# A change to a kernel

A Trainium2 kernel in Tile. Each change is traced through the code before it is run; then its result is given, and at the end why.

## The inputs

From the reference program:

~~~python
D_MODEL = 1024
BATCH = 1
SEQ = 512
DEPTH = 1
MEM_LEN = 256
EPS = 1e-6
MLA_HEADS = 8
Q_LORA = 384
KV_LORA = 256
D_NOPE = 64
D_ROPE = 32
D_QK = D_NOPE + D_ROPE
D_V = 64
MLA_WIDTH = MLA_HEADS * D_V
ROPE_THETA = 10000.0
Q_BLOCK = 128
SSM_GROUPS = 32
SSM_GROUP_CH = 16
SSM_WIDTH = SSM_GROUPS * SSM_GROUP_CH
SSM_STATE = 64
DT_MIN = 1e-3
DT_MAX = 1e-1
X_HEADS = 4
X_HEAD_DIM = 128
X_WIDTH = X_HEADS * X_HEAD_DIM
N_BRANCH = 3
D_FF = 2816
CONV_WIDTH = 3
IN_WIDTH = Q_LORA + KV_LORA + D_ROPE + SSM_WIDTH + X_WIDTH + N_BRANCH * D_MODEL
kernel_name = "hybrid_mla_s5_memxattn_convffn"
~~~

The reference program's inputs, by name, type and shape:

~~~text
x: float32 [1, 512, 1024]
mem: float32 [1, 256, 1024]
positions: int32 [1, 512]
norm_mix_g: float32 [1, 1024]
w_in: float32 [1, 1024, 4768]
q_a_norm_g: float32 [1, 384]
w_q_b: float32 [1, 384, 768]
kv_a_norm_g: float32 [1, 256]
w_kv_b: float32 [1, 256, 1024]
q_norm_g: float32 [1, 96]
k_norm_g: float32 [1, 96]
w_o_mla: float32 [1, 512, 1024]
ssm_lambda_re: float32 [1, 32, 64]
ssm_lambda_im: float32 [1, 32, 64]
ssm_log_dt: float32 [1, 32]
ssm_b_re: float32 [1, 32, 64, 16]
ssm_b_im: float32 [1, 32, 64, 16]
ssm_c_re: float32 [1, 32, 16, 64]
ssm_c_im: float32 [1, 32, 16, 64]
ssm_d: float32 [1, 32, 16]
w_glu: float32 [1, 512, 512]
b_glu: float32 [1, 512]
w_o_ssm: float32 [1, 512, 1024]
mem_norm_g: float32 [1, 1024]
w_mem_kv: float32 [1, 1024, 1024]
xq_norm_g: float32 [1, 128]
xk_norm_g: float32 [1, 128]
w_o_cross: float32 [1, 512, 1024]
b_gate: float32 [1, 3072]
w_out: float32 [1, 1024, 1024]
norm_ffn_g: float32 [1, 1024]
w_up: float32 [1, 1024, 5632]
conv_w: float32 [1, 3, 5632]
conv_b: float32 [1, 5632]
w_down: float32 [1, 2816, 1024]
~~~

## The kernel

This version passes the check below. Parts that the changes do not touch are left out, as marked.

~~~python
from contextlib import ExitStack
import numpy as np
import concourse.bass as bass
import concourse.tile as tile
from concourse import mybir
from concourse._compat import with_exitstack
from concourse.masks import make_identity
F32 = mybir.dt.float32
F32R = mybir.dt.float32r
I32 = mybir.dt.int32
AF = mybir.ActivationFunctionType
ALU = mybir.AluOpType
AX = mybir.AxisListType
D, L, MEM = 1024, 512, 256
KC = D // 128
NT = L // 128
QL, KVL, NOPE, ROPE, DQK, DV, HEADS = 384, 256, 64, 32, 96, 64, 8
SW, XW, XH, XD = 512, 512, 4, 128
DFF = 2816
NFF = DFF // 128
GP = 16
EPS = 1e-6
NK2 = 63
THETA = 10000.0
PV = {}
_o = 0
for _n, _w in (("norm_mix_g", 8), ("q_a_g", 3), ("kv_a_g", 2), ("mem_g", 8), ("b_gate", 24), ("b_glu", 4),
               ("norm_ffn_g", 8), ("conv_w", 132), ("conv_b", 44), ("xq_g", 1), ("xk_g", 1),
               ("q_g", 1), ("k_nope_g", 1), ("inv_freq", 1), ("sign", 1)):
    PV[_n] = _o
    _o += _w
NPV = _o
def _split_bits(v, bits):
    m, e = np.frexp(v)
    return float(np.ldexp(np.floor(m * 2.0 ** bits) / 2.0 ** bits, e))
TWO_PI = 2.0 * np.pi
P1 = _split_bits(TWO_PI, 12)
P2 = _split_bits(TWO_PI - P1, 12)
P3 = float(np.float32(TWO_PI - P1 - P2))
MAGIC = 12582912.0
PI_LO = 3.1415925
@with_exitstack
def hybrid_layer_kernel(ctx, tc, xT, memT, pos, pv, grow, lam, sbc, dcol, wu, wa, wkr, wqb, wkvb, wglu, wxq, wmem,
                        wg, woa, wob, woc, wout, wup, wdn, outT, dbg=None):
    nc = tc.nc
    V, S, P, T = nc.vector, nc.scalar, nc.gpsimd, nc.tensor
    cp = ctx.enter_context(tc.tile_pool(name="const", bufs=1))
    k8p = ctx.enter_context(tc.tile_pool(name="k8", bufs=4))
    k2p = ctx.enter_context(tc.tile_pool(name="k2", bufs=NK2))
    smp = ctx.enter_context(tc.tile_pool(name="sml", bufs=24))
    wrp = ctx.enter_context(tc.tile_pool(name="wr", bufs=3))
    wsp = ctx.enter_context(tc.tile_pool(name="ws", bufs=3))
    psp = ctx.enter_context(tc.tile_pool(name="ps", bufs=1, space=bass.MemoryType.PSUM))
    cnt = [0]
    def nm(b):
        cnt[0] += 1
        return f"{b}_{cnt[0]}"
    def k8(shape, dt=F32, b="k8"):
        return k8p.tile(shape, dt, tag="k8", name=nm(b))
    def k2(shape, dt=F32, b="k2"):
        return k2p.tile(shape, dt, tag="k2", name=nm(b))
    def sml(shape, b="sm"):
        return smp.tile(shape, F32, tag="sml", name=nm(b))
    def sml32(shape, b):
        return smp.tile(shape, F32, tag="s32", name=nm(b), bufs=2)
    def cst(shape, dt=F32, b="c"):
        n = nm(b)
        return cp.tile(shape, dt, tag=n, name=n)
    PSB = {"mm": 3, "sc": 2, "tr": 2, "sm": 1}
    def ps(tag, shape=None):
        return psp.tile(shape or [128, 512], F32, tag=tag, name=nm("ps" + tag), bufs=PSB[tag])
    def tt(out, a, b, op, eng=None):
        (eng or V).tensor_tensor(out, a, b, op=op)
    def mul(out, a, b, eng=None):
        tt(out, a, b, ALU.mult, eng)
    def add(out, a, b, eng=None):
        tt(out, a, b, ALU.add, eng)
    def sub(out, a, b, eng=None):
        tt(out, a, b, ALU.subtract, eng)
    def ts(out, a, s1, s2, o0, o1, eng=None):
        (eng or V).tensor_scalar(out, a, s1, s2, op0=o0, op1=o1)
    def split(hi, lo, src, scale=None):
        if scale is None:
            S.activation(hi, src, AF.Copy)
            sub(lo, src, hi.bitcast(F32))
        else:
            S.activation(hi, src, AF.Copy, scale=scale)
            V.scalar_tensor_tensor(lo, src, scale, hi.bitcast(F32), op0=ALU.mult, op1=ALU.subtract)
    def rsqrt(out, in_, n):
        P.tensor_tensor(out, in_, mhalf[:, :n], op=ALU.pow)
    def bc(ap, shape):
        return ap.to_broadcast(shape)
    def wunit(src, cols):
        r = wrp.tile([128, 1024], F32, tag="wr", name=nm("wr"))
        nc.sync.dma_start(r[:, :cols], src)
        s = wsp.tile([128, 2, 1024], F32R, tag="ws", name=nm("ws"))
        split(s[:, 0, :cols], s[:, 1, :cols], r[:, :cols])
        return s
    def mm3(out, lh, ll, rh, rl, start, stop):
        T.matmul(out, lh, rh, start=start, stop=False)
        T.matmul(out, lh, rl, start=False, stop=False)
        T.matmul(out, ll, rh, start=False, stop=stop)
    pvt = cst([128, NPV], b="pv")
    nc.gpsimd.dma_start(pvt, pv)
    def pc(name, i=0):
        return pvt[:, PV[name] + i:PV[name] + i + 1]
    ones = cst([128, 1], b="ones")
    V.memset(ones, 1.0)
    mhalf = cst([128, 32], b="mhalf")
    V.memset(mhalf, -0.5)
    idt = cst([128, 128], b="idt")
    make_identity(nc, idt)
    idr = cst([128, 128], F32R, b="idr")
    V.tensor_copy(idr, idt)
    mtmp = k2([128, 128], b="mtmp")
    P.memset(mtmp, 0.0)
    P.affine_select(out=mtmp, in_=mtmp, compare_op=ALU.is_ge, fill=-1e30, base=0, pattern=[[-1, 128]],
                    channel_multiplier=1)
    maskr = cst([128, 128], F32R, b="maskr")
    V.tensor_copy(maskr, mtmp)
    xs = [[k2([128, L], F32R, b="xs") for _ in range(KC)] for _ in range(2)]
    acc = k2([128, L], b="accx")
    ups = [ps("mm"), ps("mm"), ps("mm"), ps("sc")]
    us = []
    for kc in range(KC):
        xc = k2([128, L], b="xc")
        nc.sync.dma_start(xc, xT[:, kc])
        if kc % 2 == 0:
            us.append(wunit(wu[:, kc:kc + 2].rearrange("p k n -> p (k n)"), 1024))
        split(xs[0][kc], xs[1][kc], xc, scale=pc("norm_mix_g", kc))
        if kc == 0:
            S.activation(acc, xc, AF.Square)
        else:
            sq = k2([128, L], b="sqx")
            S.activation(sq, xc, AF.Square)
            add(acc, acc, sq, P)
        u = us[kc // 2]
        w = slice((kc % 2) * 512, (kc % 2) * 512 + 512)
        for s in range(4):
            mm3(ups[s], xs[0][kc][:, s::4], xs[1][kc][:, s::4], u[:, 0, w], u[:, 1, w], kc == 0, kc == KC - 1)
    pm = ps("sm")
    for t in range(4):
        T.matmul(pm[:, t:t + 1], acc[:, t * 128:(t + 1) * 128], ones, start=True, stop=True)
        T.matmul(pm[:, 4 + t:5 + t], acc[:, t::4], ones, start=True, stop=True)
    mx = cst([128, 8], b="mx")
    ts(mx, pm[:, :8], 1.0 / D, EPS, ALU.mult, ALU.add)
    rx = cst([128, 8], b="rx")
    rsqrt(rx, mx, 8)
    ex = cst([128, 4], b="ex")
    ts(ex, mx[:, :4], EPS, None, ALU.mult, ALU.bypass)
    def bcast_rows(dst, r):
        pb = ps("mm")
        for t in range(4):
            T.matmul(pb[:, t * 128:(t + 1) * 128], bc(r[:, t:t + 1], [128, 128]), idt, start=True, stop=True)
        V.tensor_copy(dst, pb)
    rB = cp.tile([128, L], F32, tag="rB", name="rB")
    bcast_rows(rB, rx)
    UA = k8([128, GP, 4, 32], b="UA")
    for s in range(4):
        S.activation(UA[:, :, s], ups[s].rearrange("p (g c) -> p g c", c=32), AF.Copy, scale=rx[:, 4 + s:5 + s])
    def reduce_angle(a, k, kh):
        ts(k, a, 1.0 / TWO_PI, MAGIC, ALU.mult, ALU.add)
        ts(k, k, -MAGIC, None, ALU.add, ALU.bypass)
# ... lines 164 to 173 left out
        ts(a, a, PI_LO, -PI_LO, ALU.min, ALU.max)
    def cmul(dr, di, xr, xi, ar, ai, t1, t2, eng):
        mul(t1, xr, ar, eng)
        mul(t2, xi, ai, eng)
        sub(dr, t1, t2, eng)
        mul(t1, xr, ai, eng)
        mul(t2, xi, ar, eng)
        add(di, t1, t2, eng)
    ss = {}
    def ssm_params():
        lm = cst([128, 3, GP], b="lam")
        nc.gpsimd.dma_start(lm, lam)
        dc = cst([32, GP], b="dcol")
        nc.gpsimd.dma_start(dc, dcol)
        lr, li = lm[:, 0], lm[:, 1]
        w = [cst([128, GP], b="sw") for _ in range(15)]
        dt, mag, th, k, kh, sn, cs, ar, ai, er, den, fr, fi, t1, m4 = w
        S.activation(dt, lm[:, 2], AF.Exp)
        mul(mag, lr, dt)
        S.activation(mag, mag, AF.Exp)
        mul(th, li, dt)
        reduce_angle(th, k, kh)
        S.activation(sn, th, AF.Sin)
        S.activation(cs, th, AF.Sin, scale=0.5)
        mul(cs, cs, cs)
        ts(cs, cs, -2.0, 1.0, ALU.mult, ALU.add)
        mul(ar, mag, cs)
        mul(ai, mag, sn)
        ts(er, ar, -1.0, None, ALU.add, ALU.bypass)
        mul(den, lr, lr)
        mul(t1, li, li)
        add(den, den, t1)
        V.reciprocal(den, den)
        mul(fr, er, lr)
        mul(t1, ai, li)
        add(fr, fr, t1)
        mul(fr, fr, den)
        mul(fi, ai, lr)
        mul(t1, er, li)
        sub(fi, fi, t1)
        mul(fi, fi, den)
        mul(m4, mag, mag)
        mul(m4, m4, m4)
        pw = []
        c, sv = cs, sn
        for i in range(8):
            c2, s2 = cst([128, GP], b="pwc"), cst([128, GP], b="pws")
            mul(t1, sv, sv)
            mul(c2, c, c)
            sub(c2, c2, t1)
            mul(t1, c, sv)
            ts(s2, t1, 2.0, None, ALU.mult, ALU.bypass)
            c, sv = c2, s2
            if i >= 1:
                pw.append((c, sv))
        ss.update(ar=ar, ai=ai, fr=fr, fi=fi, m4=m4, dc=dc, pw=pw)
    def gen_ssm():
# ... lines 231 to 235 left out
        t1, t2, cn = bt[:, 4], bt[:, 5], bt[:, 6]
        def b16(x):
            return bc(x.unsqueeze(2), [128, GP, 16])
# ... lines 239 to 243 left out
        t1, t2 = ci, bt[:, 7]
# ... lines 245 to 255 left out
        U = []
        for g in range(4):
            pt = ps("tr", [128, 4, 128])
# ... lines 259 to 262 left out
        yield
        def pad(src, n):
            d = k2([128, 4 * n, 2, 16], b="pad")
            P.memset(d, 0.0)
            for h in range(2):
                S.copy(d[64 * h:64 * h + 64, :, h], src[64 * h:64 * h + 64])
            return d.rearrange("p (g n) h c -> p g n (h c)", n=n)
        yTs = k8([128, 4, L], b="yT")
        ss["y"] = yTs
        for g in range(4):
            gs = slice(4 * g, 4 * g + 4)
            def b3(x, n):
                return bc(x[:, gs].unsqueeze(2), [128, 4, n])
# ... lines 276 to 279 left out
            BT = [k2([128, 4, 128], b="BT") for _ in range(2)]
            for r in range(2):
                pt = ps("tr", [128, 4, 128])
# ... lines 283 to 287 left out
            pk = ps("tr", [128, 4, 128])
# ... lines 289 to 298 left out
            M = k2(sh, b="M")
# ... lines 300 to 303 left out
            E = [k2([128, 4, 128], b="E") for _ in range(2)]
# ... lines 305 to 314 left out
            z = [ps("sc", [128, 4, 128]) for _ in range(2)]
# ... lines 316 to 327 left out
            Y = [a, b]
# ... lines 329 to 333 left out
            X = [k2(zs, b="X") for _ in range(2)]
# ... lines 335 to 345 left out
            py = ps("sc", [128, 4, 128])
            for i in range(4):
                T.matmul(py[:, i], U[g][:, i], M[:, i].rearrange("p t c -> p (t c)"), start=True, stop=False)
                T.matmul(py[:, i], X[0][:, i], Gd[0][:, i].rearrange("p t c -> p (t c)"), start=False, stop=False)
                T.matmul(py[:, i], X[1][:, i], Gd[1][:, i].rearrange("p t c -> p (t c)"), start=False, stop=True)
            yg = k2([128, 4, 4, 32], b="yg")
            S.activation(yg.rearrange("p t g c -> p g t c"), py.rearrange("p g (t c) -> p g t c", c=32),
                         AF.Gelu_apprx_tanh)
            pt = ps("tr")
            for t in range(4):
                T.transpose(pt[:, t * 128:(t + 1) * 128], yg[:, t].rearrange("p g c -> p (g c)"), idt)
            S.copy(yTs[:, g], pt)
            yield
    def dense(w, c0, kn, rhs, out):
        for k in range(kn):
            sl = slice(c0 + k * 128, c0 + k * 128 + 128)
            mm3(out, w[:, 0, sl], w[:, 1, sl], rhs[0][k], rhs[1][k], k == 0, k == kn - 1)
    SB = {}
    def gen_glu():
        ysp = [[k2([128, L], F32R, b="ysp") for _ in range(4)] for _ in range(2)]
        for g in range(4):
            split(ysp[0][g], ysp[1][g], ss["y"][:, g])
        o = [[k2([128, L], F32R, b="ssmo") for _ in range(4)] for _ in range(2)]
        SB["ssm"] = o
        for m2 in range(2):
            u = wunit(wglu[m2], 1024)
            for i in range(2):
                m = 2 * m2 + i
                p = ps("mm")
                dense(u, i * 512, 4, ysp, p)
                sg = k2([128, L], b="sg")
                S.activation(sg, p, AF.Sigmoid, bias=pc("b_glu", m))
                mul(sg, sg, ss["y"][:, m], P)
                split(o[0][m], o[1][m], sg)
            yield
    merged = {}
    def mg(m):
        if m not in merged:
            merged[m] = k2([128, L], b="merged")
        return merged[m]
    def gen_gate(i, sink):
        for m in range(KC):
            p = ps("mm")
            dense(wunit(wg[i * KC + m], 1024), 0, KC, xs, p)
            t = k2([128, L], b="gt")
            mul(t, p, rB)
            o = sink(m)
            S.activation(o, t, AF.Sigmoid, bias=pc("b_gate", i * KC + m))
            yield
    def gen_branch(i, key, w, perm=False, gated=False):
        br = SB[key]
        for m2 in range(4):
            g = {}
            if not gated:
                for j in range(2):
                    m = 2 * m2 + j
                    p = ps("mm")
                    dense(wunit(wg[i * KC + m], 1024), 0, KC, xs, p)
                    t = k2([128, L], b="gt")
                    mul(t, p, rB)
                    S.activation(t, t, AF.Sigmoid, bias=pc("b_gate", i * KC + m))
                    g[m] = t
                    yield
            u = wunit(w[m2], 1024)
            for j in range(2):
                m = 2 * m2 + j
                p = ps("mm")
                dense(u, j * 512, 4, br, p)
                if perm:
                    src = p.rearrange("p (t j) -> p j t", t=4)
                    vw = lambda a: a.rearrange("p (j t) -> p j t", t=4)
                else:
                    src, vw = p, lambda a: a
                if gated:
                    mul(vw(mg(m)), src, vw(mg(m)))
                else:
                    mul(vw(g[m]), src, vw(g[m]))
                    add(mg(m), mg(m), g[m], P)
            yield
    ml = {}
    def gen_stage_a():
        cq = [[k2([128, L], F32R, b="cq") for _ in range(3)] for _ in range(2)]
        ckv = [[k2([128, L], F32R, b="ckv") for _ in range(2)] for _ in range(2)]
        sqb, mcq, mckv, e2 = [cst([128, n], b="st") for n in (20, 4, 4, 4)]
        for m in range(5):
            p = ps("mm")
            dense(wunit(wa[m], 1024), 0, KC, xs, p)
            sq = k2([128, L], b="sq")
            S.activation(sq, p, AF.Square)
            if m < 3:
                split(cq[0][m], cq[1][m], p, scale=pc("q_a_g", m))
            else:
                split(ckv[0][m - 3], ckv[1][m - 3], p, scale=pc("kv_a_g", m - 3))
            pm = ps("sm")
            for t in range(4):
                T.matmul(pm[:, t:t + 1], sq[:, t * 128:(t + 1) * 128], ones, start=True, stop=True)
            V.tensor_copy(sqb[:, 4 * m:4 * m + 4], pm[:, 0:4])
            yield
        ssq = cst([128, 4], b="st")
        V.tensor_reduce(ssq, sqb[:, 0:12].rearrange("p (m t) -> p t m", t=4), axis=AX.X, op=ALU.add)
        V.scalar_tensor_tensor(mcq, ssq, 1.0 / QL, ex, op0=ALU.mult, op1=ALU.add)
        ts(e2, mcq, EPS * DQK, None, ALU.mult, ALU.bypass)
        V.tensor_reduce(ssq, sqb[:, 12:20].rearrange("p (m t) -> p t m", t=4), axis=AX.X, op=ALU.add)
        V.scalar_tensor_tensor(mckv, ssq, 1.0 / KVL, ex, op0=ALU.mult, op1=ALU.add)
        pi = k2([128, L], I32, b="pi")
        nc.gpsimd.dma_start(pi, pos)
        ang, ka, kb = k2([128, L], b="ang"), k2([128, L], b="ka"), k2([128, L], b="kb")
        V.tensor_copy(ang, pi)
        ts(ang, ang, pc("inv_freq"), None, ALU.mult, ALU.bypass)
        reduce_angle(ang, ka, kb)
        tq = k2([128, L], b="tq")
# ... lines 457 to 462 left out
        pt = ps("tr", [128, 4, 128])
# ... lines 464 to 471 left out
        p = ps("mm")
# ... lines 473 to 478 left out
        pt = ps("tr", [128, 4, 128])
# ... lines 480 to 486 left out
        V.tensor_reduce(skr, sqk, axis=AX.X, op=ALU.add)
# ... lines 488 to 493 left out
        mul(ke, ke, ttok)
        Rk = cst([128, 4, 32], b="Rk")
        add(Rk, ke[:, :, 0:32], ke[:, :, 32:64])
        rat, ak, svk, qr = [cst([128, 4], b="st") for _ in range(4)]
        V.reciprocal(rat, mx[:, 0:4])
        mul(rat, rat, mckv)
        mul(ak, rat, skr)
        ts(ak, ak, 1.0 / DQK, None, ALU.mult, ALU.bypass)
        V.scalar_tensor_tensor(ak, mckv, EPS, ak, op0=ALU.mult, op1=ALU.add)
        rsqrt(svk, mckv, 4)
        P.tensor_tensor(qr, rat, phalf[:, :4], op=ALU.pow)
        ml.update(cq=cq, ckv=ckv, e2=e2, ak=ak, svk=svk, qr=qr, Rk=Rk, tq=tq)
        yield
    phalf = cst([128, 4], b="phalf")
    V.memset(phalf, 0.5)
    def softmax(sc, n, scale, width):
        nmx = sml([128, n], b="nmx")
        V.tensor_reduce(nmx, sc, axis=AX.X, op=ALU.max, negate=True)
        nms = sml([128, n], b="nms")
        mul(nms, nmx, scale)
        e = k2([128, n, width], b="e")
        sm = sml([128, n], b="sum")
        for i in range(n):
            S.activation(e[:, i], sc[:, i], AF.Exp, bias=nms[:, i:i + 1], scale=scale[:, i:i + 1],
                         accum_out=sm[:, i:i + 1])
        rc = sml([128, n], b="rc")
        V.reciprocal(rc, sm)
        for i in range(n):
            ts(e[:, i], e[:, i], rc[:, i:i + 1], None, ALU.mult, ALU.bypass)
        return e
    def gen_mla():
        at = [[k2([128, L], F32R, b="at") for _ in range(4)] for _ in range(2)]
        SB["mla"] = at
        cq, ckv, tq = ml["cq"], ml["ckv"], ml["tq"]
        for hp in range(4):
            u = wunit(wkvb[hp], 512)
            kn = k2([128, 4, 128], b="kn")
            vv = [k2([128, 4, 128], F32R, b="vv") for _ in range(2)]
            for t2 in range(2):
                p = ps("mm", [128, 2, 256])
                for ti in range(2):
                    t = 2 * t2 + ti
                    for k in range(2):
                        mm3(p[:, ti], ckv[0][k][:, t * 128:(t + 1) * 128], ckv[1][k][:, t * 128:(t + 1) * 128],
                            u[:, 0, k * 256:k * 256 + 256], u[:, 1, k * 256:k * 256 + 256], k == 0, k == 1)
                S.copy(kn[:, 2 * t2:2 * t2 + 2], p[:, :, 0:128])
                for ti in range(2):
                    t = 2 * t2 + ti
                    split(vv[0][:, t], vv[1][:, t], p[:, ti, 128:256], scale=ml["svk"][:, t:t + 1])
            sq = k2([128, 4, 128], b="sqn")
            mul(sq, kn, kn, P)
            sk = sml([128, 4, 2], b="sk")
            V.tensor_reduce(sk, sq.rearrange("p t (h d) -> p t h d", h=2), axis=AX.X, op=ALU.add)
            mk = sml([128, 4, 2], b="mk")
            V.scalar_tensor_tensor(mk, sk, 1.0 / DQK, bc(ml["ak"].unsqueeze(2), [128, 4, 2]), op0=ALU.mult,
                                   op1=ALU.add)
            nk, nkr = sml([128, 4, 2], b="nk"), sml([128, 4, 2], b="nkr")
            P.tensor_tensor(nk.rearrange("p t h -> p (t h)"), mk.rearrange("p t h -> p (t h)"), mhalf[:, :8],
                            op=ALU.pow)
            mul(nkr, nk, bc(ml["qr"].unsqueeze(2), [128, 4, 2]), P)
            u = wunit(wqb[hp], 768)
            pm = ps("sm")
            qk = []
            for hh in range(2):
                qx = [k2([128, L], F32R, b="qk") for _ in range(4)]
                p = ps("mm")
                dense(u, hh * 384, 3, cq, p)
                sq = k2([128, L], b="sqq")
                S.activation(sq[:96], p[:96], AF.Square)
                for t in range(4):
                    T.matmul(pm[:, hh * 4 + t:hh * 4 + t + 1], sq[:96, t * 128:(t + 1) * 128], ones[:96], start=True,
                             stop=True)
                qf = k2([128, L], b="qf")
                mul(qf, p, tq)
                split(qx[0], qx[1], qf)
                kh = k2([128, 4, 128], b="kh")
                mul(kh[:, :, 0:64], kn[:, :, hh * 64:hh * 64 + 64], bc(nk[:, :, hh:hh + 1], [128, 4, 64]), P)
                for o in (64, 96):
                    mul(kh[:, :, o:o + 32], ml["Rk"], bc(nkr[:, :, hh:hh + 1], [128, 4, 32]), P)
                pt = ps("tr")
                for t in range(4):
                    T.transpose(pt[:, t * 128:(t + 1) * 128], kh[:, t], idt)
                split(qx[2], qx[3], pt)
                qk.append(qx)
                yield
            mq, sc = sml([128, 8], b="mq"), sml([128, 8], b="qsc")
            for hh in range(2):
                add(mq[:, hh * 4:hh * 4 + 4], pm[:, hh * 4:hh * 4 + 4], ml["e2"])
            rsqrt(sc, mq, 8)
            for hh in range(2):
                qh, ql, kh, kl = qk[hh]
                PT = [k8([128, 13, 128], F32R, b="PT") for _ in range(2)]
                for qt in range(4):
                    n = (qt + 1) * 128
                    q = slice(qt * 128, n)
                    p = ps("sc")
                    mm3(p[:, :n], qh[:, q], ql[:, q], kh[:, :n], kl[:, :n], True, False)
                    T.matmul(p[:, qt * 128:n], idr, maskr, start=False, stop=True)
                    e = softmax(p[:, None, :n], 1, sc[:, hh * 4 + qt:hh * 4 + qt + 1], n)
                    pt = ps("tr")
                    for kb in range(qt + 1):
                        T.transpose(pt[:, kb * 128:(kb + 1) * 128], e[:, 0, kb * 128:(kb + 1) * 128], idt)
                    sl = slice(3 * qt, 4 * qt + 1)
                    split(PT[0][:, sl].rearrange("p a b -> p (a b)"), PT[1][:, sl].rearrange("p a b -> p (a b)"),
                          pt[:, :n])
                yield
                po = ps("mm")
                for kb in range(4):
                    sl = slice(4 * kb, 10 + kb, 3)
                    mm3(po[:, kb * 128:], vv[0][:, kb], vv[1][:, kb], PT[0][:, sl], PT[1][:, sl], kb == 0, kb == 3)
                r = slice(hh * 64, hh * 64 + 64)
                split(at[0][hp][r], at[1][hp][r], po[r])
                yield
    xa = {}
    def gen_mem():
        pm = ps("sm")
        am = k2([128, MEM], b="am")
        ms = [[k2([128, 2, MEM], F32R, b="ms") for _ in range(4)] for _ in range(2)]
        for k2_ in range(4):
            mt = k2([128, 2, MEM], b="mt")
            nc.sync.dma_start(mt, memT[:, 2 * k2_:2 * k2_ + 2])
            sqm = k2([128, 2, MEM], b="sqm")
            S.activation(sqm, mt, AF.Square)
            for i in range(2):
                if k2_ + i == 0:
                    P.tensor_copy(am, sqm[:, i])
                else:
                    add(am, am, sqm[:, i], P)
                split(ms[0][k2_][:, i], ms[1][k2_][:, i], mt[:, i], scale=pc("mem_g", 2 * k2_ + i))
        for t in range(2):
            T.matmul(pm[:, t:t + 1], am[:, t * 128:(t + 1) * 128], ones, start=True, stop=True)
        mm_, rm, em = [cst([128, 2], b="st") for _ in range(3)]
        ts(mm_, pm[:, 0:2], 1.0 / D, EPS, ALU.mult, ALU.add)
        rsqrt(rm, mm_, 2)
        ts(em, mm_, EPS * XD, None, ALU.mult, ALU.bypass)
        yield
        kx = [k2([128, XW], b="kx") for _ in range(2)]
        vx = [[k2([128, XW], F32R, b="vx") for _ in range(2)] for _ in range(2)]
        for half in range(2):
            pp = [ps("mm"), ps("mm")]
            for k2_ in range(4):
                u = wunit(wmem[half * 4 + k2_], 1024)
                for i in range(2):
                    k = 2 * k2_ + i
                    w = slice(i * 512, i * 512 + 512)
                    for t in range(2):
                        mm3(pp[t], ms[0][k2_][:, i, t * 128:(t + 1) * 128], ms[1][k2_][:, i, t * 128:(t + 1) * 128],
                            u[:, 0, w], u[:, 1, w], k == 0, k == KC - 1)
                yield
            for t in range(2):
                if half == 0:
                    S.copy(kx[t], pp[t])
                else:
                    split(vx[0][t], vx[1][t], pp[t], scale=rm[:, t:t + 1])
        sk = sml([128, 2, XH], b="skx")
        for t in range(2):
            sq = k2([128, XW], b="sqkx")
            mul(sq, kx[t], kx[t], P)
            V.tensor_reduce(sk[:, t], sq.rearrange("p (h d) -> p h d", h=XH), axis=AX.X, op=ALU.add)
            ts(sk[:, t], sk[:, t], em[:, t:t + 1], None, ALU.add, ALU.bypass)
        nk = sml([128, 2, XH], b="nkx")
        rsqrt(nk.rearrange("p t h -> p (t h)"), sk.rearrange("p t h -> p (t h)"), 8)
        ts(nk, nk, float(np.sqrt(XD)), None, ALU.mult, ALU.bypass)
        for t in range(2):
            kv = kx[t].rearrange("p (h d) -> p h d", h=XH)
            mul(kv, kv, bc(nk[:, t].unsqueeze(2), [128, XH, XD]), P)
        kT = []
        for h2 in range(2):
            pt = ps("tr", [128, 2, MEM])
            for i in range(2):
                for t in range(2):
                    h = 2 * h2 + i
                    T.transpose(pt[:, i, t * 128:(t + 1) * 128], kx[t][:, h * 128:(h + 1) * 128], idt)
            kT.append([k2([128, 2, MEM], F32R, b="kxT") for _ in range(2)])
            split(kT[h2][0], kT[h2][1], pt)
        xa.update(kT=kT, vx=vx)
        yield
    def gen_cross():
        gx = cst([128, 1], b="gx")
        mul(gx, pc("xq_g"), pc("xk_g"))
        ex128 = cst([128, 4], b="ex128")
        ts(ex128, ex, float(XD), None, ALU.mult, ALU.bypass)
        o = [[k2([128, L], F32R, b="xo") for _ in range(XH)] for _ in range(2)]
        SB["cross"] = o
        kT, vx = xa["kT"], xa["vx"]
        for h in range(XH):
            p = ps("mm")
            dense(wunit(wxq[h], 1024), 0, KC, xs, p)
            sq = k2([128, L], b="sqx")
            S.activation(sq, p, AF.Square)
            pm = ps("sm")
            for t in range(4):
                T.matmul(pm[:, t:t + 1], sq[:, t * 128:(t + 1) * 128], ones, start=True, stop=True)
            q = [k2([128, L], F32R, b="xq") for _ in range(2)]
            split(q[0], q[1], p, scale=gx)
            mq, sc = sml([128, 4], b="mqx"), sml([128, 4], b="scx")
            add(mq, pm[:, 0:4], ex128)
            rsqrt(sc, mq, 4)
            yield
            PT = [k8([128, 2, L], F32R, b="PTx") for _ in range(2)]
            kh, kl = kT[h // 2][0][:, h % 2], kT[h // 2][1][:, h % 2]
            for q2 in range(2):
                pscore = ps("sc", [128, 2, MEM])
                for i in range(2):
                    qs = slice((2 * q2 + i) * 128, (2 * q2 + i + 1) * 128)
                    mm3(pscore[:, i], q[0][:, qs], q[1][:, qs], kh, kl, True, True)
                e = softmax(pscore, 2, sc[:, 2 * q2:2 * q2 + 2], MEM)
                pt = ps("tr", [128, 2, 256])
                for mt_ in range(2):
                    for i in range(2):
                        T.transpose(pt[:, mt_, i * 128:(i + 1) * 128], e[:, i, mt_ * 128:(mt_ + 1) * 128], idt)
                split(PT[0][:, :, q2 * 256:(q2 + 1) * 256], PT[1][:, :, q2 * 256:(q2 + 1) * 256], pt)
            yield
            po = ps("mm")
            for mt_ in range(2):
                vs = slice(h * 128, (h + 1) * 128)
                mm3(po, vx[0][mt_][:, vs], vx[1][mt_][:, vs], PT[0][:, mt_], PT[1][:, mt_], mt_ == 0, mt_ == 1)
            split(o[0][h], o[1][h], po)
            yield
    def w_out_ffn():
        ms = [[k2([128, L], F32R, b="mrg") for _ in range(KC)] for _ in range(2)]
        for m in range(KC):
            split(ms[0][m], ms[1][m], mg(m))
        x1, hs = [], [[], []]
        acc2 = k2([128, L], b="acc2")
        for m in range(KC):
            xm = k2([128, L], b="x1")
            nc.sync.dma_start(xm, xT[:, m])
            x1.append(xm)
            p = ps("mm")
            dense(wunit(wout[m], 1024), 0, KC, ms, p)
            add(xm, p, xm)
            for r in range(2):
                hs[r].append(k2([128, L], F32R, b="hs"))
            split(hs[0][m], hs[1][m], xm, scale=pc("norm_ffn_g", m))
            if m == 0:
                S.activation(acc2, xm, AF.Square)
            else:
                sq = k2([128, L], b="sq2")
                S.activation(sq, xm, AF.Square)
                add(acc2, acc2, sq, P)
        pm = ps("sm")
        for t in range(4):
            T.matmul(pm[:, t:t + 1], acc2[:, t * 128:(t + 1) * 128], ones, start=True, stop=True)
        m2, r2 = cst([128, 4], b="st"), cst([128, 4], b="st")
        ts(m2, pm[:, 0:4], 1.0 / D, EPS, ALU.mult, ALU.add)
        rsqrt(r2, m2, 4)
        r2B = cp.tile([128, L], F32, tag="rB", name="r2B")
        bcast_rows(r2B, r2)
        act = [[], []]
        big = [k8([128, 4, L], F32R, b="act") for _ in range(4)]
        for j in range(NFF):
            for r in range(2):
# ... lines 747 to 750 left out
                p = ps("mm")
# ... lines 752 to 762 left out
            mul(y[0], y[0], y[1], P)
            split(act[0][j], act[1][j], y[0])
        for m in range(KC):
            p = ps("mm")
            for k0, kn in ((0, 8), (8, 8), (16, 6)):
                u = wunit(wdn[m, :, k0 * 128:(k0 + kn) * 128], kn * 128)
                for k in range(k0, k0 + kn):
                    sl = slice((k - k0) * 128, (k - k0) * 128 + 128)
                    mm3(p, u[:, 0, sl], u[:, 1, sl], act[0][k], act[1][k], k == 0, k == NFF - 1)
            o = k2([128, L], b="o")
            add(o, p, x1[m])
            nc.sync.dma_start(outT[m], o)
    def adv(g, n=1):
        for _ in range(n):
            if next(g, "end") == "end":
                return False
        return True
    def run(g):
        while adv(g):
            pass
    def chain(*gs):
        for g in gs:
            yield from g
    def weave(*pairs):
        live = list(pairs)
        while live:
            live = [(g, n) for g, n in live if adv(g, n)]
    ssm_params()
    weave((gen_ssm(), 1), (chain(gen_gate(1, mg), gen_mem()), 1))
    weave((gen_cross(), 1), (chain(gen_glu(), gen_branch(1, "ssm", wob, perm=True, gated=True), gen_stage_a()), 1))
    ma, fl = gen_mla(), gen_branch(2, "cross", woc)
    while adv(ma, 2):
        adv(fl)
    run(fl)
    run(gen_branch(0, "mla", woa))
    w_out_ffn()
def _pack(w):
    k, m = w.shape
    return np.ascontiguousarray(
        w.reshape(k // 128, 128, m // 128, 128).transpose(2, 1, 0, 3).reshape(m // 128, 128, k))
def _pairs(p):
    n, q, k = p.shape
    return np.ascontiguousarray(p.reshape(n // 2, 2, q, k).transpose(0, 2, 1, 3).reshape(n // 2, q, 2 * k))
def _rows(w):
    k, n = w.shape
    return np.ascontiguousarray(w.reshape(k // 128, 128, n).transpose(1, 0, 2))
def _cols(v):
    return np.asarray(v).reshape(-1, 128).T
def _layout(inp):
    a = {k: np.asarray(v) for k, v in inp.items()}
# ... lines 813 to 822 left out
    freq = np.concatenate([np.zeros(64, f), inv, inv, inv, inv])
    sign = np.concatenate([np.ones(96, f), -np.ones(16, f), np.ones(16, f)])
    cols = [_cols(w["norm_mix_g"]), _cols(w["q_a_norm_g"]), _cols(w["kv_a_norm_g"]), _cols(w["mem_norm_g"]),
            _cols(w["b_gate"]), _cols(w["b_glu"]), _cols(w["norm_ffn_g"]), _cols(w["conv_w"].reshape(-1)),
# ... lines 827 to 831 left out
    def gpn(v):
        return v.reshape(GP, 2 * 64).T
# ... lines 834 to 863 left out
def kernel(**inputs):
# ... lines 865 to 868 left out
    args = [nc.dram_tensor(k, v.shape, mybir.dt.from_np(v.dtype), kind="ExternalInput").ap()
            for k, v in arrays.items()]
    args.append(nc.dram_tensor("out_0_dram", (KC, 128, L), F32, kind="ExternalOutput").ap())
# ... lines 872 to 877 left out
~~~

## The check

Each version is built for the chip and then run in the instruction-level simulator with its race detector on. The run must end, and the outputs must be finite and agree with the reference within bounds. A version can fail by a data race, a semaphore race, a deadlock, NaN or inf, wrong values, a read of memory that it has not written, or a refusal by the build. The simulator fills memory that was never written with NaN and refuses most reads of bytes that still belong to an earlier tile. Tile gives a tile its slot at its first write; tiles of one tag take their slots in the order in which the code first writes them, while other ready work may be reordered; a deadlock over slots is found when the kernel is built.

## Change 1, to the kernel above

~~~diff
--- before.py
+++ after.py
@@ -20,7 +20,7 @@
 NFF = DFF // 128
 GP = 16
 EPS = 1e-6
-NK2 = 63
+NK2 = 67
 THETA = 10000.0
 PV = {}
 _o = 0
@@ -49,7 +49,7 @@
     k2p = ctx.enter_context(tc.tile_pool(name="k2", bufs=NK2))
     smp = ctx.enter_context(tc.tile_pool(name="sml", bufs=24))
     wrp = ctx.enter_context(tc.tile_pool(name="wr", bufs=3))
-    wsp = ctx.enter_context(tc.tile_pool(name="ws", bufs=3))
+    wsp = ctx.enter_context(tc.tile_pool(name="ws", bufs=2))
     psp = ctx.enter_context(tc.tile_pool(name="ps", bufs=1, space=bass.MemoryType.PSUM))
     cnt = [0]
     def nm(b):
@@ -66,7 +66,7 @@
     def cst(shape, dt=F32, b="c"):
         n = nm(b)
         return cp.tile(shape, dt, tag=n, name=n)
-    PSB = {"mm": 3, "sc": 2, "tr": 2, "sm": 1}
+    PSB = {"mm": 2, "sc": 3, "tr": 2, "sm": 1}
     def ps(tag, shape=None):
         return psp.tile(shape or [128, 512], F32, tag=tag, name=nm("ps" + tag), bufs=PSB[tag])
     def tt(out, a, b, op, eng=None):
@@ -120,7 +120,7 @@
     V.tensor_copy(maskr, mtmp)
     xs = [[k2([128, L], F32R, b="xs") for _ in range(KC)] for _ in range(2)]
     acc = k2([128, L], b="accx")
-    ups = [ps("mm"), ps("mm"), ps("mm"), ps("sc")]
+    ups = [ps("mm"), ps("mm"), ps("sc"), ps("sc")]
     us = []
     for kc in range(KC):
         xc = k2([128, L], b="xc")
@@ -374,15 +374,22 @@
                 p = ps("mm")
                 dense(u, i * 512, 4, ysp, p)
                 sg = k2([128, L], b="sg")
-                S.activation(sg, p, AF.Sigmoid, bias=pc("b_glu", m))
-                mul(sg, sg, ss["y"][:, m], P)
-                split(o[0][m], o[1][m], sg)
+                gate(sg, p, hb("b_glu", m))
+                V.scalar_tensor_tensor(sg, sg, 1.0, ss["y"][:, m], op0=ALU.add, op1=ALU.mult)
+                split(o[0][m], o[1][m], sg, scale=0.5)
             yield
     merged = {}
     def mg(m):
         if m not in merged:
             merged[m] = k2([128, L], b="merged")
         return merged[m]
+    hbias = cst([128, 28], b="hbias")
+    ts(hbias, pvt[:, PV["b_gate"]:PV["b_gate"] + 28], 0.5, None, ALU.mult, ALU.bypass)
+    def hb(name, m):
+        o = PV[name] - PV["b_gate"] + m
+        return hbias[:, o:o + 1]
+    def gate(out, in_, bias):
+        S.activation(out, in_, AF.Tanh, scale=0.5, bias=bias)
     def gen_gate(i, sink):
         for m in range(KC):
             p = ps("mm")
@@ -390,7 +397,7 @@
             t = k2([128, L], b="gt")
             mul(t, p, rB)
             o = sink(m)
-            S.activation(o, t, AF.Sigmoid, bias=pc("b_gate", i * KC + m))
+            gate(o, t, hb("b_gate", i * KC + m))
             yield
     def gen_branch(i, key, w, perm=False, gated=False):
         br = SB[key]
@@ -403,7 +410,7 @@
                     dense(wunit(wg[i * KC + m], 1024), 0, KC, xs, p)
                     t = k2([128, L], b="gt")
                     mul(t, p, rB)
-                    S.activation(t, t, AF.Sigmoid, bias=pc("b_gate", i * KC + m))
+                    gate(t, t, hb("b_gate", i * KC + m))
                     g[m] = t
                     yield
             u = wunit(w[m2], 1024)
@@ -416,10 +423,9 @@
                     vw = lambda a: a.rearrange("p (j t) -> p j t", t=4)
                 else:
                     src, vw = p, lambda a: a
-                if gated:
-                    mul(vw(mg(m)), src, vw(mg(m)))
-                else:
-                    mul(vw(g[m]), src, vw(g[m]))
+                o = vw(mg(m) if gated else g[m])
+                V.scalar_tensor_tensor(o, o, 1.0, src, op0=ALU.add, op1=ALU.mult)
+                if not gated:
                     add(mg(m), mg(m), g[m], P)
             yield
     ml = {}
@@ -521,88 +527,99 @@
         for i in range(n):
             ts(e[:, i], e[:, i], rc[:, i:i + 1], None, ALU.mult, ALU.bypass)
         return e
-    def gen_mla():
-        at = [[k2([128, L], F32R, b="at") for _ in range(4)] for _ in range(2)]
-        SB["mla"] = at
+    def mla_project(hp):
         cq, ckv, tq = ml["cq"], ml["ckv"], ml["tq"]
-        for hp in range(4):
-            u = wunit(wkvb[hp], 512)
-            kn = k2([128, 4, 128], b="kn")
-            vv = [k2([128, 4, 128], F32R, b="vv") for _ in range(2)]
-            for t2 in range(2):
-                p = ps("mm", [128, 2, 256])
-                for ti in range(2):
-                    t = 2 * t2 + ti
-                    for k in range(2):
-                        mm3(p[:, ti], ckv[0][k][:, t * 128:(t + 1) * 128], ckv[1][k][:, t * 128:(t + 1) * 128],
-                            u[:, 0, k * 256:k * 256 + 256], u[:, 1, k * 256:k * 256 + 256], k == 0, k == 1)
-                S.copy(kn[:, 2 * t2:2 * t2 + 2], p[:, :, 0:128])
-                for ti in range(2):
-                    t = 2 * t2 + ti
-                    split(vv[0][:, t], vv[1][:, t], p[:, ti, 128:256], scale=ml["svk"][:, t:t + 1])
-            sq = k2([128, 4, 128], b="sqn")
-            mul(sq, kn, kn, P)
-            sk = sml([128, 4, 2], b="sk")
-            V.tensor_reduce(sk, sq.rearrange("p t (h d) -> p t h d", h=2), axis=AX.X, op=ALU.add)
-            mk = sml([128, 4, 2], b="mk")
-            V.scalar_tensor_tensor(mk, sk, 1.0 / DQK, bc(ml["ak"].unsqueeze(2), [128, 4, 2]), op0=ALU.mult,
-                                   op1=ALU.add)
-            nk, nkr = sml([128, 4, 2], b="nk"), sml([128, 4, 2], b="nkr")
-            P.tensor_tensor(nk.rearrange("p t h -> p (t h)"), mk.rearrange("p t h -> p (t h)"), mhalf[:, :8],
-                            op=ALU.pow)
-            mul(nkr, nk, bc(ml["qr"].unsqueeze(2), [128, 4, 2]), P)
-            u = wunit(wqb[hp], 768)
+        u = wunit(wkvb[hp], 512)
+        kn = k2([128, 4, 128], b="kn")
+        vv = [k2([128, 4, 128], F32R, b="vv") for _ in range(2)]
+        for t2 in range(2):
+            p = ps("mm", [128, 2, 256])
+            for ti in range(2):
+                t = 2 * t2 + ti
+                for k in range(2):
+                    mm3(p[:, ti], ckv[0][k][:, t * 128:(t + 1) * 128], ckv[1][k][:, t * 128:(t + 1) * 128],
+                        u[:, 0, k * 256:k * 256 + 256], u[:, 1, k * 256:k * 256 + 256], k == 0, k == 1)
+            S.copy(kn[:, 2 * t2:2 * t2 + 2], p[:, :, 0:128])
+            for ti in range(2):
+                t = 2 * t2 + ti
+                split(vv[0][:, t], vv[1][:, t], p[:, ti, 128:256], scale=ml["svk"][:, t:t + 1])
+        sq = k2([128, 4, 128], b="sqn")
+        mul(sq, kn, kn, P)
+        sk, mk, nk, nkr = [sml([128, 4, 2], b="nk") for _ in range(4)]
+        V.tensor_reduce(sk, sq.rearrange("p t (h d) -> p t h d", h=2), axis=AX.X, op=ALU.add)
+        V.scalar_tensor_tensor(mk, sk, 1.0 / DQK, bc(ml["ak"].unsqueeze(2), [128, 4, 2]), op0=ALU.mult, op1=ALU.add)
+        rsqrt(nk.rearrange("p t h -> p (t h)"), mk.rearrange("p t h -> p (t h)"), 8)
+        mul(nkr, nk, bc(ml["qr"].unsqueeze(2), [128, 4, 2]), P)
+        yield
+        u = wunit(wqb[hp], 768)
+        mq, sc = sml([128, 8], b="mq"), sml([128, 8], b="qsc")
+        qk = []
+        for hh in range(2):
+            qx = [k2([128, L], F32R, b="qk") for _ in range(4)]
+            p = ps("mm")
+            dense(u, hh * 384, 3, cq, p)
+            sq = k2([128, L], b="sqq")
+            S.activation(sq[:96], p[:96], AF.Square)
             pm = ps("sm")
-            qk = []
-            for hh in range(2):
-                qx = [k2([128, L], F32R, b="qk") for _ in range(4)]
-                p = ps("mm")
-                dense(u, hh * 384, 3, cq, p)
-                sq = k2([128, L], b="sqq")
-                S.activation(sq[:96], p[:96], AF.Square)
-                for t in range(4):
-                    T.matmul(pm[:, hh * 4 + t:hh * 4 + t + 1], sq[:96, t * 128:(t + 1) * 128], ones[:96], start=True,
-                             stop=True)
-                qf = k2([128, L], b="qf")
-                mul(qf, p, tq)
-                split(qx[0], qx[1], qf)
-                kh = k2([128, 4, 128], b="kh")
-                mul(kh[:, :, 0:64], kn[:, :, hh * 64:hh * 64 + 64], bc(nk[:, :, hh:hh + 1], [128, 4, 64]), P)
-                for o in (64, 96):
-                    mul(kh[:, :, o:o + 32], ml["Rk"], bc(nkr[:, :, hh:hh + 1], [128, 4, 32]), P)
-                pt = ps("tr")
-                for t in range(4):
-                    T.transpose(pt[:, t * 128:(t + 1) * 128], kh[:, t], idt)
-                split(qx[2], qx[3], pt)
-                qk.append(qx)
-                yield
-            mq, sc = sml([128, 8], b="mq"), sml([128, 8], b="qsc")
-            for hh in range(2):
-                add(mq[:, hh * 4:hh * 4 + 4], pm[:, hh * 4:hh * 4 + 4], ml["e2"])
-            rsqrt(sc, mq, 8)
+            for t in range(4):
+                T.matmul(pm[:, t:t + 1], sq[:96, t * 128:(t + 1) * 128], ones[:96], start=True, stop=True)
+            add(mq[:, hh * 4:hh * 4 + 4], pm[:, 0:4], ml["e2"])
+            qf = k2([128, L], b="qf")
+            mul(qf, p, tq)
+            split(qx[0], qx[1], qf)
+            if hh == 1:
+                rsqrt(sc, mq, 8)
+            kh = k2([128, 4, 128], b="kh")
+            mul(kh[:, :, 0:64], kn[:, :, hh * 64:hh * 64 + 64], bc(nk[:, :, hh:hh + 1], [128, 4, 64]), P)
+            for o in (64, 96):
+                mul(kh[:, :, o:o + 32], ml["Rk"], bc(nkr[:, :, hh:hh + 1], [128, 4, 32]), P)
+            pt = ps("tr")
+            for t in range(4):
+                T.transpose(pt[:, t * 128:(t + 1) * 128], kh[:, t], idt)
+            split(qx[2], qx[3], pt)
+            qk.append(qx)
+            yield
+        ml[hp] = (vv, qk, sc)
+    def mla_attend(hp):
+        vv, qk, sc = ml[hp]
+        at = [k2([128, L], F32R, b="at") for _ in range(2)]
+        SB.setdefault("mla", ([], []))
+        for r in range(2):
+            SB["mla"][r].append(at[r])
+        PT = [[k8([128, 13, 128], F32R, b="PT") for _ in range(2)] for _ in range(2)]
+        for qt in range(4):
+            n = (qt + 1) * 128
+            q = slice(qt * 128, n)
+            sl = slice(3 * qt, 4 * qt + 1)
             for hh in range(2):
                 qh, ql, kh, kl = qk[hh]
-                PT = [k8([128, 13, 128], F32R, b="PT") for _ in range(2)]
-                for qt in range(4):
-                    n = (qt + 1) * 128
-                    q = slice(qt * 128, n)
-                    p = ps("sc")
-                    mm3(p[:, :n], qh[:, q], ql[:, q], kh[:, :n], kl[:, :n], True, False)
-                    T.matmul(p[:, qt * 128:n], idr, maskr, start=False, stop=True)
-                    e = softmax(p[:, None, :n], 1, sc[:, hh * 4 + qt:hh * 4 + qt + 1], n)
-                    pt = ps("tr")
-                    for kb in range(qt + 1):
-                        T.transpose(pt[:, kb * 128:(kb + 1) * 128], e[:, 0, kb * 128:(kb + 1) * 128], idt)
-                    sl = slice(3 * qt, 4 * qt + 1)
-                    split(PT[0][:, sl].rearrange("p a b -> p (a b)"), PT[1][:, sl].rearrange("p a b -> p (a b)"),
-                          pt[:, :n])
+                p = ps("sc")
+                mm3(p[:, :n], qh[:, q], ql[:, q], kh[:, :n], kl[:, :n], True, False)
+                T.matmul(p[:, qt * 128:n], idr, maskr, start=False, stop=True)
+                e = softmax(p[:, None, :n], 1, sc[:, hh * 4 + qt:hh * 4 + qt + 1], n)
+                pt = ps("tr")
+                for kb in range(qt + 1):
+                    T.transpose(pt[:, kb * 128:(kb + 1) * 128], e[:, 0, kb * 128:(kb + 1) * 128], idt)
+                split(PT[hh][0][:, sl].rearrange("p a b -> p (a b)"), PT[hh][1][:, sl].rearrange("p a b -> p (a b)"),
+                      pt[:, :n])
+            yield
+        for hh in range(2):
+            po = ps("mm")
+            for kb in range(4):
+                sl = slice(4 * kb, 10 + kb, 3)
+                mm3(po[:, kb * 128:], vv[0][:, kb], vv[1][:, kb], PT[hh][0][:, sl], PT[hh][1][:, sl], kb == 0, kb == 3)
+            r = slice(hh * 64, hh * 64 + 64)
+            split(at[0][r], at[1][r], po[r])
+            yield
+    def gen_mla():
+        yield from mla_project(0)
+        for hp in range(4):
+            g = mla_project(hp + 1) if hp < 3 else iter(())
+            for i, _ in enumerate(mla_attend(hp)):
+                if 1 <= i <= 3:
+                    next(g, None)
                 yield
-                po = ps("mm")
-                for kb in range(4):
-                    sl = slice(4 * kb, 10 + kb, 3)
-                    mm3(po[:, kb * 128:], vv[0][:, kb], vv[1][:, kb], PT[0][:, sl], PT[1][:, sl], kb == 0, kb == 3)
-                r = slice(hh * 64, hh * 64 + 64)
-                split(at[0][hp][r], at[1][hp][r], po[r])
+            for _ in g:
                 yield
     xa = {}
     def gen_mem():
@@ -639,12 +656,12 @@
                     for t in range(2):
                         mm3(pp[t], ms[0][k2_][:, i, t * 128:(t + 1) * 128], ms[1][k2_][:, i, t * 128:(t + 1) * 128],
                             u[:, 0, w], u[:, 1, w], k == 0, k == KC - 1)
-                yield
             for t in range(2):
                 if half == 0:
                     S.copy(kx[t], pp[t])
                 else:
                     split(vx[0][t], vx[1][t], pp[t], scale=rm[:, t:t + 1])
+            yield
         sk = sml([128, 2, XH], b="skx")
         for t in range(2):
             sq = k2([128, XW], b="sqkx")
@@ -713,7 +730,7 @@
     def w_out_ffn():
         ms = [[k2([128, L], F32R, b="mrg") for _ in range(KC)] for _ in range(2)]
         for m in range(KC):
-            split(ms[0][m], ms[1][m], mg(m))
+            split(ms[0][m], ms[1][m], mg(m), scale=0.5)
         x1, hs = [], [[], []]
         acc2 = k2([128, L], b="acc2")
         for m in range(KC):
@@ -788,12 +805,9 @@
         while live:
             live = [(g, n) for g, n in live if adv(g, n)]
     ssm_params()
-    weave((gen_ssm(), 1), (chain(gen_gate(1, mg), gen_mem()), 1))
-    weave((gen_cross(), 1), (chain(gen_glu(), gen_branch(1, "ssm", wob, perm=True, gated=True), gen_stage_a()), 1))
-    ma, fl = gen_mla(), gen_branch(2, "cross", woc)
-    while adv(ma, 2):
-        adv(fl)
-    run(fl)
+    weave((gen_ssm(), 1), (chain(gen_stage_a(), gen_gate(1, mg)), 1))
+    weave((chain(gen_mem(), gen_cross()), 1), (chain(gen_glu(), gen_branch(1, "ssm", wob, perm=True, gated=True)), 1))
+    weave((gen_mla(), 2), (gen_branch(2, "cross", woc), 1))
     run(gen_branch(0, "mla", woa))
     w_out_ffn()
 def _pack(w):
~~~

### Trace

1. The diff, hunk by hunk.
 - `NK2` goes 63 to 67 and `ws` bufs go 3 to 2 (SBUF tags k2 and ws).
 - `PSB` becomes mm 2, sc 3, tr 2, sm 1; `ups` takes mm, mm, sc, sc.
 - `gen_glu`: Sigmoid and a GpSimd multiply become `gate` (Tanh) and a Vector `scalar_tensor_tensor`, with split scale 0.5.
 - New `hbias` [128,28], `hb`, `gate`; `gen_gate` and `gen_branch` use them.
 - `gen_branch`: the product becomes (o+1)*src in place.
 - `gen_mla` becomes `mla_project`, `mla_attend` and a driver. `pm` is now per head, and `PT` is four k8 tiles per pair.
 - `gen_mem`: the yield moves from each `k2_` trip to after each half's evacuation.
 - `w_out_ffn`: the split of `mg(m)` takes scale 0.5.
 - Driver: `gen_stage_a` moves to the first weave and `gen_mem` to the second; MLA is woven at 2:1.

2. Space. k2 gains 4 × 2048 = 8192 bytes per partition; ws loses 2*1024*4 = 8192; `hbias` adds 112. In bytes: k2 137216, k8 4*8192 = 32768, wr 12288, ws 16384, together 198656. Visible constants: pv 956, idt, idr and maskr 1536, rB 2048, the SSM small tiles 960+1024+256, Rk 512, sml 768, and a few hundred for the rest, about 8.5 KB. That gives roughly 207200 of about 212992 usable, by the SBUF figure in the Trainium skill. Constants in left-out lines are not counted, so the total is not exact; the change itself is 112 bytes, or 128 if padded. PSUM: 2+3+2+1 = 8 banks, all of them.

3. Do the gates keep their values? sigmoid(x) = 0.5(1+tanh(x/2)). `gate` computes tanh(0.5*in + bias), and `hbias` is 0.5 times 28 columns from `PV["b_gate"]`. The table puts `b_gate` (24) directly before `b_glu` (4), so `hb("b_glu", m)` is column 24+m. In glu, `(sg+1)*y` is followed by `split(..., scale=0.5)`: hi = 0.5*sg, lo = 0.5*sg - hi. All three branches sum (tanh+1)*src into merged, and the single factor 0.5 sits in the split of `mg(m)`. No other reader of merged is printed. The values agree.

4. Are the new operands legal? `scalar_tensor_tensor(o, o, 1.0, src)` has one SBUF and one PSUM input on Vector; two PSUM inputs would be wrong, one is allowed. In place, input and output are the same view element for element, the permuted case included. The glu form has two SBUF inputs, both starting at partition 0, hence the same quadrant. `hbias` is written by Vector after the `pvt` load and before any generator runs; Tile orders both by the tile dependencies.

5. mm with two banks. `ups[0:2]` hold both while `bcast_rows` asks for a third before the `UA` copies appear. Is that a cycle? The `UA` activations read `ups` and `rx`, not `rB`, so they are ready work and free the banks; `pb` then gets its slot. Next, `gen_mem`'s `pp` holds both banks for a half. The old yield would have let glu's `p` fall between; now the yield follows `S.copy(kx[t], pp[t])` or the split, so both are drained first. Every other visible `ps("mm")` is evacuated before its yield. The `sc` `ups` tiles use 2 of 3.

6. ws with two slots. Which unit lives across a yield? Only `u = wunit(wqb[hp], 768)`, between hh=0 and hh=1. Meanwhile `gen_branch` uses one unit at a time, none across a yield. Two live at most. The opening loop's `us` units are each dead before the next pair of kc needs the slot after next.

7. sm, tr, k8. `pm` in `mla_project` is drained by `add(mq..., pm[:, 0:4], ...)` within its step, so one bank serves. k8 in attend: four `PT` tiles against four slots. `yT` dies with glu, the cross `PTx` tiles end with weave 2, and `gen_branch` takes no k8. The next pair's four follow the previous pair's `po` reads, so they fit. In weave 2, `yT` plus two `PTx` is three.

8. k2 in weave 1. Counting only the printed yields of `gen_ssm`, at group g=3 it formerly met 4 merged tiles; now it meets `cq` 6 and `ckv` 2, that is 8. On that count growth is 4, the same as 67-63. By the printed yields the tail of `gen_stage_a` falls in round 6, when the visible SSM yields are spent. The SSM's own total is partly left out.

9. k2 in weave 2. Base: xs 16, cq/ckv/tq 11, merged 8 = 35. Round 2: ms 8, kx 2, ysp 8, ssmo 8 gives 61, plus `sg` 62. This fits; ysp then dies.

10. k2 in weave 3. Base 35 plus cross `o` 8 = 43. Worst case is attend(2) with project(3): `at` for pairs 0 and 1 is 4, vv 2, qk 8, giving 57; project(3)'s kn 1 and vv 2 give 60. The hh=0 call comes at i=2, the 18th MLA yield, in round 9, when 8 branch steps have run: m2=2 has both `g` tiles live, 62. Then `qf` with qx0 and qx1 is 65. `kh` dies at the transposes, so four qx make 66. Does hh=1 add four more on top? It runs at i=3, after qt=3 has read the old qk for the last time, so 8 slots are free; branch step 9 has freed `g` too. The `e` at qt=3 makes at most 65 by then. All stay within 67.

11. Names and order in MLA. `ml[hp] = (vv, qk, sc)` runs when project is exhausted: for 0 by `yield from`, for later ones by `for _ in g`, which follows the three `next(g)` calls at i=1..3. attend(hp+1) reads it afterwards. `rsqrt(sc, mq, 8)` runs at hh==1, when both halves of `mq` are written. `SB["mla"]` gets hi and lo appended for hp 0..3, so `br[0][k]` holds four tiles before branch 0. Each `at` gets rows 0–63 and 64–127 from the two heads. Score, mask and PT slices are unchanged, so `slice(4*kb, 10+kb, 3)` reads only written blocks.

12. Producers before consumers in the driver: merged gates (weave 1) before branch 1; `xa` by chain before cross; `SB["ssm"]` before branch 1; `SB["cross"]` before branch 2; `ml` and `phalf` before MLA. Each holds.

13. Weighing. No fault is found. The riskiest new point is the k2 pressure of project(3) woven with attend(2), 66 of 67, closed by `if 1 <= i <= 3: next(g, None)`, which delays hh=1 until the old qk is dead. Next is `pp` on both mm banks, closed by the moved `yield`. Remaining doubt lies in left-out lines and exact space. The forecast is that the version passes.

Verdict before the run: it passes the check (chance of passing: 86 in 100).

### Result

The version passed the check.

## Why change 1 passed

A near version deadlocked:

~~~text
DeadlockException: Deadlock detected!
Tile psmm_375_1952 (needed by I-1953, InstMatmult from kernel.py::100) is waiting for a slot of tag 'mm' of pool 'ps' (bufs=2); all of that tag's slots are held by psmm_369_1928, psmm_370_1929.
Tile ws_386_2040 (needed by I-2041, InstActivation from kernel.py::84) is waiting for a slot of tag 'ws' of pool 'ws' (bufs=2); all of that tag's slots are held by ws_374_1949, ws_382_2007.
Tile wr_393_2105 (needed by I-2106, InstDMACopy from kernel.py::95) is waiting for a slot of tag 'wr' of pool 'wr' (bufs=3); all of that tag's slots are held by wr_385_2038, wr_387_2055, wr_391_2088.
[cut]
~~~

From that version to this one:

~~~diff
--- before.py
+++ after.py
@@ -657,5 +657,4 @@
                         mm3(pp[t], ms[0][k2_][:, i, t * 128:(t + 1) * 128], ms[1][k2_][:, i, t * 128:(t + 1) * 128],
                             u[:, 0, w], u[:, 1, w], k == 0, k == KC - 1)
-                yield
             for t in range(2):
                 if half == 0:
@@ -663,4 +662,5 @@
                 else:
                     split(vx[0][t], vx[1][t], pp[t], scale=rm[:, t:t + 1])
+            yield
         sk = sml([128, 2, XH], b="skx")
         for t in range(2):
~~~

The easiest place to break is `gen_mem`. `pp = [ps("mm"), ps("mm")]` takes both slots of a tag cut to 2, while the woven generator also asks for `ps("mm")`. The passing code yields only after `S.copy(kx[t], pp[t])` or the split, so each half is fully issued and drained before another step asks for a bank.

The near version yielded after every `k2_` trip. Counting `nm` calls from its printed names gives:
- `psmm_369` and `psmm_370` are `pp`.
- `ws_374` and `psmm_375` are glu's second unit and its output.
- `ws_382` is the first unit of `gen_branch`.
- `ws_386` is the weight unit of the third `k2_` trip.

The cycle follows. `psmm_375` waits for a bank held by `pp`. `pp` needs its remaining matmuls, whose weights go into `ws_386`. `ws_386` waits for `ws_374` and `ws_382`. `ws_374` cannot be released until the matmul into `psmm_375` runs, and `ws_382` feeds an mm tile queued behind that one. The blocked `wr_393` is a further result.

The rule comes from the message and the stated slot order: a tag's tiles are first written in code order. Two `ws` slots and two mm banks together made the cycle; the moved `yield` removes it.

On a chip. No chip run of this version is shown, and a pass in the simulator leaves that open.

The trace in hindsight. Step 5 decided it: it saw that "The old yield would have let glu's `p` fall between" and closed on the moved `yield`. It did not work out the `ws` half of the cycle, and step 13 ranked this place second, behind k2 pressure. The recounts agree: 198656 bytes for the four large pools, 66 of 67 k2 slots in step 10, the 18th MLA yield in round 9. Steps 2, 5 and 8 rested partly on left-out lines; the pass settles that the space fits, that the SSM's unseen tiles do not deadlock over slots, and that the tail of `gen_stage_a` fits two mm banks.

To carry over. When a pool tag's bufs are cut in a kernel of woven generators, check each `yield` for tiles still held across it that fill a whole tag, and follow whether finishing them needs a second tag that the other generator can fill.
